# Start-up of the input projection: where the row transposes sit in the first weight chunk, and which engine takes the row sums of squares

A Trainium2 kernel in raw Bass, reviewed for correctness before it was run.

## The reference

~~~python
import math
import jax
import jax.numpy as jnp
from jax import lax
import numpy as np
D_MODEL = 1024
BATCH = 1
SEQ = 512
DEPTH = 1
DEC_BATCH = 1
DEC_SEQ = 256
PAST_LEN = 128
A_HEADS = 4
A_HD = 64
A_VD = 2 * A_HD
A_ROT = A_HD // 4
A_THETA = 500000.0
Q_BLOCK = 128
R_HEADS = 4
R_DK = 64
R_DV = 2 * R_DK
R_CHUNK = 128
R_THETA = 10000.0
N_GROUPS = 4
EXPERTS_PER_GROUP = 8
N_EXPERTS = N_GROUPS * EXPERTS_PER_GROUP
TOP_K = 2
D_EXPERT = 512
EXPERT_BLOCK = 256
EPS = 1e-6
A_QK_W = A_HEADS * 2 * A_HD
A_V_W = A_HEADS * A_VD
R_QK_W = R_HEADS * R_DK
R_V_W = R_HEADS * R_DV
IN_WIDTHS = (A_QK_W, A_QK_W, A_V_W, R_QK_W, R_QK_W, R_V_W, R_V_W, D_MODEL, D_MODEL)
D_IN = sum(IN_WIDTHS)
kernel_name = 'hybrid_diffattn_retention_hmoe'
def rmsnorm(x, g=None):
    xf = x.astype(jnp.float32)
    y = xf * lax.rsqrt(jnp.mean(xf * xf, axis=-1, keepdims=True) + EPS)
    if g is not None:
        y = y * g.astype(jnp.float32)
    return y.astype(x.dtype)
def partial_rotary(x, pos, rot_dim, theta):
    inv = theta ** (-jnp.arange(0, rot_dim, 2, dtype=jnp.float32) / rot_dim)
    ang = pos[:, None] * inv[None, :]
    cos = jnp.cos(ang)
    sin = jnp.sin(ang)
    xf = x.astype(jnp.float32)
    half = rot_dim // 2
    x1 = xf[..., :half]
    x2 = xf[..., half:rot_dim]
    out = jnp.concatenate([x1 * cos - x2 * sin, x2 * cos + x1 * sin, xf[..., rot_dim:]], axis=-1)
    return out.astype(x.dtype)
def diff_attention(q, k, v, lam, subln_g, lam_init):
    B, S = q.shape[0], q.shape[1]
    pos = jnp.arange(S, dtype=jnp.float32)
    q = partial_rotary(jnp.transpose(q, (0, 2, 3, 1, 4)), pos, A_ROT, A_THETA)
    k = partial_rotary(jnp.transpose(k, (0, 2, 3, 1, 4)), pos, A_ROT, A_THETA)
    v = jnp.transpose(v, (0, 2, 1, 3))
    nb = S // Q_BLOCK
    qb = jnp.moveaxis(q.reshape(B, A_HEADS, 2, nb, Q_BLOCK, A_HD), 3, 0)
    scale = A_HD ** -0.5
    def one_block(qblk):
        s = jnp.einsum('bhcqd,bhckd->bhcqk', qblk, k, preferred_element_type=jnp.float32) * scale
        p = jax.nn.softmax(s, axis=-1)
        a = p[:, :, 0] - lam * p[:, :, 1]
        return jnp.einsum('bhqk,bhkv->bhqv', a.astype(v.dtype), v)
    o = lax.map(one_block, qb)
    o = jnp.transpose(o, (1, 0, 3, 2, 4)).reshape(B, S, A_HEADS, A_VD)
    o = rmsnorm(o, subln_g) * (1.0 - lam_init)
    return o.reshape(B, S, A_V_W)
def _decay_scan(u, decay, reverse):
    def step(state, u_i):
        return decay * state + u_i, state
    _, states = lax.scan(step, jnp.zeros_like(u[:, :, 0]), jnp.moveaxis(u, 2, 0), reverse=reverse)
    return jnp.moveaxis(states, 0, 2)
def retention(q, k, v, decay_f, decay_b):
    B, S = q.shape[0], q.shape[1]
    C = R_CHUNK
    n = S // C
    f32 = jnp.float32
    pos = jnp.arange(S, dtype=f32)
    qf = partial_rotary(jnp.transpose(q, (0, 2, 1, 3)).astype(f32), pos, R_DK, R_THETA)
    kf = partial_rotary(jnp.transpose(k, (0, 2, 1, 3)).astype(f32), pos, R_DK, R_THETA) * (R_DK ** -0.5)
    vf = jnp.transpose(v, (0, 2, 1, 3)).astype(f32)
    qc = qf.reshape(B, R_HEADS, n, C, R_DK)
    kc = kf.reshape(B, R_HEADS, n, C, R_DK)
    vc = vf.reshape(B, R_HEADS, n, C, R_DV)
    lgf = -jnp.exp(decay_f.astype(f32))[:, None]
    lgb = -jnp.exp(decay_b.astype(f32))[:, None]
    idx = jnp.arange(C, dtype=f32)
    rel = idx[:, None] - idx[None, :]
    mask = (jnp.where(rel >= 0, jnp.exp(lgf[:, :, None] * jnp.maximum(rel, 0.0)), 0.0)
            + jnp.where(rel < 0, jnp.exp(lgb[:, :, None] * jnp.maximum(-rel, 0.0)), 0.0))
    s = jnp.einsum('bhncd,bhnmd->bhncm', qc, kc) * mask[None, :, None]
    y = jnp.einsum('bhncm,bhnmv->bhncv', s, vc)
    uf = jnp.einsum('bhncd,bhncv->bhndv', kc * jnp.exp(lgf * (C - 1 - idx))[None, :, None, :, None], vc)
    sf = _decay_scan(uf, jnp.exp(lgf * C)[:, :, None], reverse=False)
    y = y + jnp.einsum('bhncd,bhndv->bhncv', qc * jnp.exp(lgf * (idx + 1))[None, :, None, :, None], sf)
    ub = jnp.einsum('bhncd,bhncv->bhndv', kc * jnp.exp(lgb * idx)[None, :, None, :, None], vc)
    sb = _decay_scan(ub, jnp.exp(lgb * C)[:, :, None], reverse=True)
    y = y + jnp.einsum('bhncd,bhndv->bhncv', qc * jnp.exp(lgb * (C - idx))[None, :, None, :, None], sb)
    y = rmsnorm(y.reshape(B, R_HEADS, S, R_DV))
    return jnp.transpose(y, (0, 2, 1, 3)).reshape(B, S, R_V_W).astype(v.dtype)
def token_mixer(xn, w_in, lam_q1, lam_k1, lam_q2, lam_k2, subln_g, ret_decay_f, ret_decay_b,
                w_pa, w_pb, w_out, lam_init):
    B, S, _ = xn.shape
    f32 = jnp.float32
    z = jnp.einsum('bsd,de->bse', xn, w_in)
    qa, ka, va, qr, kr, vr, gr, ga, gb = jnp.split(z, np.cumsum(IN_WIDTHS)[:-1].tolist(), axis=-1)
    lam = (jnp.exp(jnp.sum(lam_q1.astype(f32) * lam_k1.astype(f32)))
           - jnp.exp(jnp.sum(lam_q2.astype(f32) * lam_k2.astype(f32))) + lam_init)
    oa = diff_attention(qa.reshape(B, S, A_HEADS, 2, A_HD), ka.reshape(B, S, A_HEADS, 2, A_HD),
                        va.reshape(B, S, A_HEADS, A_VD), lam, subln_g, lam_init)
    ob = retention(qr.reshape(B, S, R_HEADS, R_DK), kr.reshape(B, S, R_HEADS, R_DK),
                   vr.reshape(B, S, R_HEADS, R_DV), ret_decay_f, ret_decay_b)
    ob = jax.nn.silu(gr) * ob
    merged = jax.nn.sigmoid(ga) * (oa @ w_pa) + jax.nn.sigmoid(gb) * (ob @ w_pb)
    return merged @ w_out
def hier_moe(xn, w_rg, b_rg, w_re, b_re, w1, w3, w2):
    B, S, D = xn.shape
    f32 = jnp.float32
    xt = xn.reshape(-1, D)
    T = xt.shape[0]
    lg = jnp.einsum('td,dg->tg', xt, w_rg, preferred_element_type=f32) + b_rg.astype(f32)
    pg_top, g_sel = lax.top_k(jax.nn.softmax(lg, axis=-1), 1)
    le = jnp.einsum('td,gde->tge', xt, w_re, preferred_element_type=f32) + b_re.astype(f32)
    le = jnp.take_along_axis(le, g_sel[:, :, None], axis=1)[:, 0]
    pe_top, e_sel = lax.top_k(jax.nn.softmax(le, axis=-1), TOP_K)
    gate = pg_top * pe_top / jnp.sum(pe_top, axis=-1, keepdims=True)
    expert_id = (g_sel * EXPERTS_PER_GROUP + e_sel).reshape(-1)
    A = T * TOP_K
    tok = jnp.repeat(jnp.arange(T, dtype=jnp.int32), TOP_K)
    g_flat = gate.reshape(-1)
    order = jnp.argsort(expert_id)
    e_s = expert_id[order]
    tok_s = tok[order]
    g_s = g_flat[order]
    counts = jnp.bincount(expert_id, length=N_EXPERTS)
    start = jnp.cumsum(counts) - counts
    padded = (counts + EXPERT_BLOCK - 1) // EXPERT_BLOCK * EXPERT_BLOCK
    pend = jnp.cumsum(padded)
    pstart = pend - padded
    dest = pstart[e_s] + (jnp.arange(A, dtype=jnp.int32) - start[e_s])
    n_blocks = -(-A // EXPERT_BLOCK) + N_EXPERTS
    P = n_blocks * EXPERT_BLOCK
    slot_tok = jnp.zeros((P,), jnp.int32).at[dest].set(tok_s)
    slot_gate = jnp.zeros((P,), f32).at[dest].set(g_s)
    block_start = jnp.arange(n_blocks, dtype=pend.dtype) * EXPERT_BLOCK
    block_expert = jnp.minimum(jnp.searchsorted(pend, block_start, side='right'), N_EXPERTS - 1)
    def run_block(args):
        toks, gts, e = args
        xb = xt[toks]
        h = jax.nn.silu(xb @ w1[e]) * (xb @ w3[e])
        return (h @ w2[e]) * gts[:, None].astype(xt.dtype)
    yb = lax.map(run_block, (slot_tok.reshape(n_blocks, EXPERT_BLOCK),
                             slot_gate.reshape(n_blocks, EXPERT_BLOCK), block_expert))
    out = jnp.zeros_like(xt).at[slot_tok].add(yb.reshape(P, D))
    return out.reshape(B, S, D)
def trunk(x, attn_norm_g, w_in, lam_q1, lam_k1, lam_q2, lam_k2, subln_g, ret_decay_f, ret_decay_b,
          w_pa, w_pb, w_out, ffn_norm_g, w_rg, b_rg, w_re, b_re, w1, w3, w2, final_norm_g):
    for l in range(DEPTH):
        lam_init = 0.8 - 0.6 * math.exp(-0.3 * l)
        x = x + token_mixer(rmsnorm(x, attn_norm_g[l]), w_in[l], lam_q1[l], lam_k1[l], lam_q2[l],
                            lam_k2[l], subln_g[l], ret_decay_f[l], ret_decay_b[l], w_pa[l], w_pb[l],
                            w_out[l], lam_init)
        x = x + hier_moe(rmsnorm(x, ffn_norm_g[l]), w_rg[l], b_rg[l], w_re[l], b_re[l],
                         w1[l], w3[l], w2[l])
    return rmsnorm(x, final_norm_g)
def setup_inputs(seed: int = 0) -> dict:
    key = jax.random.key(seed)
    ks = jax.random.split(key, 24)
    f32 = jnp.float32
    def nrm(k, shape, scale):
        return jax.random.normal(k, shape, f32) * scale
    base_decay = jnp.log(-jnp.log1p(-(2.0 ** (-5.0 - jnp.arange(R_HEADS, dtype=f32)))))
    return {
        'x_prompt': nrm(ks[0], (BATCH, SEQ, D_MODEL), 1.0),
        'x_sample': nrm(ks[1], (DEC_BATCH, DEC_SEQ, D_MODEL), 1.0),
        'attn_norm_g': 1.0 + nrm(ks[2], (DEPTH, D_MODEL), 0.02),
        'w_in': nrm(ks[3], (DEPTH, D_MODEL, D_IN), D_MODEL ** -0.5),
        'lam_q1': nrm(ks[4], (DEPTH, A_HD), 0.1),
        'lam_k1': nrm(ks[5], (DEPTH, A_HD), 0.1),
        'lam_q2': nrm(ks[6], (DEPTH, A_HD), 0.1),
        'lam_k2': nrm(ks[7], (DEPTH, A_HD), 0.1),
        'subln_g': 1.0 + nrm(ks[8], (DEPTH, A_VD), 0.02),
        'ret_decay_f': base_decay[None, :] + nrm(ks[9], (DEPTH, R_HEADS), 0.05),
        'ret_decay_b': base_decay[None, :] + nrm(ks[10], (DEPTH, R_HEADS), 0.05),
        'w_pa': nrm(ks[11], (DEPTH, A_V_W, D_MODEL), A_V_W ** -0.5),
        'w_pb': nrm(ks[12], (DEPTH, R_V_W, D_MODEL), R_V_W ** -0.5),
        'w_out': nrm(ks[13], (DEPTH, D_MODEL, D_MODEL), D_MODEL ** -0.5),
        'ffn_norm_g': 1.0 + nrm(ks[14], (DEPTH, D_MODEL), 0.02),
        'w_rg': nrm(ks[15], (DEPTH, D_MODEL, N_GROUPS), D_MODEL ** -0.5),
        'b_rg': nrm(ks[16], (DEPTH, N_GROUPS), 0.01),
        'w_re': nrm(ks[17], (DEPTH, N_GROUPS, D_MODEL, EXPERTS_PER_GROUP), D_MODEL ** -0.5),
        'b_re': nrm(ks[18], (DEPTH, N_GROUPS, EXPERTS_PER_GROUP), 0.01),
        'w1': nrm(ks[19], (DEPTH, N_EXPERTS, D_MODEL, D_EXPERT), D_MODEL ** -0.5),
        'w3': nrm(ks[20], (DEPTH, N_EXPERTS, D_MODEL, D_EXPERT), D_MODEL ** -0.5),
        'w2': nrm(ks[21], (DEPTH, N_EXPERTS, D_EXPERT, D_MODEL), D_EXPERT ** -0.5),
        'final_norm_g': 1.0 + nrm(ks[22], (D_MODEL,), 0.02),
    }
def reference(x_prompt, x_sample, attn_norm_g, w_in, lam_q1, lam_k1, lam_q2, lam_k2, subln_g,
              ret_decay_f, ret_decay_b, w_pa, w_pb, w_out, ffn_norm_g, w_rg, b_rg, w_re, b_re,
              w1, w3, w2, final_norm_g):
    y_prompt = trunk(x_prompt, attn_norm_g, w_in, lam_q1, lam_k1, lam_q2, lam_k2, subln_g,
                     ret_decay_f, ret_decay_b, w_pa, w_pb, w_out, ffn_norm_g, w_rg, b_rg, w_re,
                     b_re, w1, w3, w2, final_norm_g)
    y_sample = trunk(x_sample, attn_norm_g, w_in, lam_q1, lam_k1, lam_q2, lam_k2, subln_g,
                     ret_decay_f, ret_decay_b, w_pa, w_pb, w_out, ffn_norm_g, w_rg, b_rg, w_re,
                     b_re, w1, w3, w2, final_norm_g)
    return (y_prompt, y_sample)
_drawn_inputs = setup_inputs
def setup_inputs(seed=0):
    import zlib
    import numpy as np
    out = dict(_drawn_inputs(seed))
    spreads = {}
    factors = {'subln_g': 2.948,
     'b_rg': 15.713,
     'b_re': 7.74,
     'final_norm_g': 22.544,
     'ffn_norm_g': 2.703}
    for name, (base, spread) in spreads.items():
        noise = np.random.default_rng([zlib.crc32(name.encode()), seed]).standard_normal(out[name].shape)
        drawn = base * np.exp(spread * noise) if base else spread * noise
        out[name] = jnp.asarray(drawn.astype(out[name].dtype))
    for name, factor in factors.items():
        out[name] = (out[name] * factor).astype(out[name].dtype)
    return out
~~~

## The kernel before

This version passed the check below.

Parts that the change does not touch are left out, as marked.

~~~python
from contextlib import ExitStack
import concourse.bass as bass
from concourse import mybir
F32 = mybir.dt.float32
F32R = mybir.dt.float32r
I32 = mybir.dt.int32
U32 = mybir.dt.uint32
ALU = mybir.AluOpType
ACT = mybir.ActivationFunctionType
AX = mybir.AxisListType
P = 128
D = 1024
KC = D // P
SEQS = (512, 256)
T = sum(SEQS)
NT = T // P
H = 4
HD = 64
VD = 128
D_IN = 5120
NCH = D_IN // 512
C_Q, C_V, C_R, C_VR, C_GR, C_GA, C_GB = 0, 1024, 1536, 2048, 2560, 3072, 4096
NG, EPG = 4, 8
NE = NG * EPG
FF = 512
CAP = 128
MAXB = T // CAP
NOV = (2 * T) // (CAP + 1)
NB = NE + NOV
QR = CAP // 4
EPS = 1e-6
LAM_INIT = 0.8 - 0.6
KB = 1024
RELW = 7 * P
PIECE = 2048
RAWS = 6
HLS = 4
ZP = 2 * NCH
PP = 8
PRE = ZP + PP
P_HI = (3, 0, 1, 2)
P_LO = (0, 1, 2, 3)
# ... lines 43 to 49 left out
NCST = _n
# ... lines 51 to 77 left out
def hybrid_layer(nc, A):
    ctx = ExitStack()
    base = (nc.sbuf_base + 63) // 64 * 64
    RAW_O, HL_O, D_O, E_O = 0, 48 * KB, 112 * KB, 160 * KB
# ... lines 82 to 93 left out
    CST_O = E_O
    cst = at("cst", CST_O, [P, NCST])
    W_O = CST_O + (NCST * 4 + 63) // 64 * 64
# ... lines 97 to 104 left out
    gn1 = small("gn1", [P, KC])
    ssq = small("ssq", [P, 32])
    rstd = small("rstd", [P, 32])
    rs_a = small("rs_a", [P, 32])
# ... lines 109 to 125 left out
    F_O = off[0]
    FREE = 212800 - F_O
    assert FREE >= 36 * KB + 2400, FREE
    xin = at("xin", F_O, [P, NT, D])
    zst = [at(f"zst{s}", F_O + 24 * KB + s * 2 * KB, [P, 512]) for s in range(4)]
    junk = at("junk", F_O + 32 * KB, [P, D])
    sqx = [at(f"sqx{s}", F_O + (24 + 4 * s) * KB, [P, D]) for s in range(2)]
    zrow = at("zrow", F_O + 36 * KB, [P, 256])
    lamr = at("lamr", F_O + 36 * KB, [P, 4, HD])
# ... lines 135 to 176 left out
    XT_O = D_O
# ... lines 178 to 191 left out
    ps = [ctx.enter_context(nc.psum_tensor(f"ps{i}", [P, 512], F32)) for i in range(8)]
# ... lines 193 to 196 left out
    z_d = nc.dram_tensor("z_scratch", [T, D_IN], F32, kind="Internal").ap()
    xn_d = nc.dram_tensor("xn_scratch", [T, D], F32, kind="Internal").ap()
    y_d = nc.dram_tensor("y_scratch", [NB * CAP, D], F32, kind="Internal").ap()
    def sem(name):
        return ctx.enter_context(nc.semaphore(name))
    with ctx:
        s_cst = sem("s_cst")
        s_par = sem("s_par")
        s_x = [sem(f"s_xt{t}") for t in range(NT)]
        s_sqv = sem("s_sqv")
        s_raw = [sem(f"s_raw{s}") for s in range(RAWS)]
# ... lines 208 to 210 left out
        s_pe = sem("s_pe")
        s_sq = sem("s_sq")
        s_dv = sem("s_dv")
        s_rstd1 = sem("s_rstd1")
# ... lines 215 to 319 left out
        ZEROS = [(q, e, e + 8) for q in range(1, 4) for e in range(0, NE, 8)] + [(q, NE, NB) for q in range(4)]
        NZ = len(ZEROS)
        O_BANK = ((2, 3, 2, 3), (5, 7, 4, 6))
# ... lines 323 to 328 left out
        SEQ_NT = (4, 2)
        ITS = [(s, h, qt) for s in range(2) for h in range(H) for qt in range(SEQ_NT[s])]
        def rotary(eng, link, v, half, cs, sn, tmp):
# ... lines 332 to 339 left out
            eng.tensor_tensor(x1, r[0], r[1], ALU.subtract)
            link(eng.tensor_tensor(x2_, r[2], r[3], ALU.add))
        @block.sync
        def _(sp):
            for t in range(2):
                sp.dma_start(xin[:, t, :], x_tiles[t]).then_inc(s_x[t], 16)
            sp.dma_start(cst[:, :], A["consts"]).then_inc(s_cst, 16)
            sp.dma_start(gn1[:, :], A["attn_norm_g"][0].rearrange("(p c) -> p c", c=KC)).then_inc(s_par, 16)
# ... lines 348 to 357 left out
            for t in range(2, NT):
                sp.dma_start(xin[:, t, :], x_tiles[t]).then_inc(s_x[t], 16)
                if t == 3:
                    z_piece(0, 1)
# ... lines 362 to 442 left out
            def e_pieces(b, e):
                for j in range(6):
                    if not isinstance(b, int):
                        rest_done(sp, b - 1, j)
                    src = e_w[("w1", "w3", "w2")[j // 2]][bass.ds(e, 1), :, (j % 2) * PIECE:(j % 2 + 1) * PIECE]
                    sp.dma_start(raw[j][:, :], src[0]).then_inc(s_raw[j], 16)
            sp.wait_ge(s_lo, PRE)
            e_pieces(0, 0)
            with sp.Fori(1, NE) as b:
                e_pieces(b, b)
            sp.wait_ge(s_nb, 1)
            nb = sp.value_load(nbi[0:1, 0:1], min_val=NE, max_val=NB)
            with sp.If(nb > NE):
                with sp.Fori(NE, nb) as b:
                    e = sp.value_load(nbi[0:1, bass.ds(b - (NE - 1), 1)], min_val=0, max_val=NE - 1)
                    e_pieces(b, e)
            sp.wait_ge(s_md, 1)
            sp.dma_start(gf[:, :], A["final_norm_g"].rearrange("(a n) -> a n", a=1).partition_broadcast(P)[:, 0, :]).then_inc(s_gf, 16)
            for t in range(NT):
                if t < NT - 2:
                    sp.wait_ge(s_yf, t + 1)
                else:
                    sp.wait_ge(s_yl, t - NT + 3)
                sp.dma_start(o_tiles[t], yo[t][:, :]).then_inc(s_out, 16)
            sp.wait_ge(s_out, 16 * NT)
        @block.tensor
        def _(pe):
            def split_mm(out, ah, al, bh, bl, first, last):
                pe.matmul(out, ah, bh, start=first, stop=False)
                pe.matmul(out, ah, bl, start=False, stop=False)
                return pe.matmul(out, al, bh, start=False, stop=last)
            def input_columns(t):
                pe.wait_ge(s_xs, t + 1)
                for j in range(2):
                    n = 2 * t + j
                    if n >= 4:
                        pe.wait_ge(s_ntc, n - 3)
                    for c in range(4):
                        mm = pe.transpose(ps[4 + n % 4][:, c * P:(c + 1) * P],
                                          xin[:, t, 4 * j + c::KC], ident)
                    mm.then_inc(s_nT, 1)
            pe.wait_ge(s_cst, 16)
            input_columns(0)
            input_columns(1)
            def z_chunk(i, m):
                for t in range(NT):
                    if isinstance(i, int) and m == 0:
                        if 1 <= t < NT - 1:
                            input_columns(t + 1)
                        pe.wait_ge(s_nth, 2 * t + 2)
                        pe.wait_ge(s_ntl, 2 * t + 2)
                    bank = ps[(6 * m + t) % 4]
                    n = 12 * i + 6 * m + t
                    if not (isinstance(i, int) and i == 0 and 6 * m + t < 4):
                        pe.wait_ge(s_zev, n - 3)
                    for j in range(2):
                        s = 2 * m + j
                        if t == 0:
                            pe.wait_ge(s_lo, 4 * i + (s + 1))
                        for k in range(4):
                            c = 4 * j + k
                            mm = split_mm(bank[:, :], xTh[:, c, t * P:(t + 1) * P], xTl[:, c, t * P:(t + 1) * P],
                                          whi[s][:, k * 512:(k + 1) * 512], wlo[s][:, k * 512:(k + 1) * 512],
                                          c == 0, c == KC - 1)
                        if t == NT - 1 and j == 0:
                            mm.then_inc(s_pe, 1)
                    mm.then_inc(s_zmm, 1)
            z_chunk(0, 0)
            z_chunk(0, 1)
            with pe.Fori(1, NCH // 2) as i:
                z_chunk(i, 0)
                z_chunk(i, 1)
            def to_columns(s):
                for g in range(12):
                    G = 12 * s + g
                    if g == 0:
                        pe.wait_ge((s_rotv, s_rotp)[s], 1)
                    if g >= 2:
                        pe.wait_ge(s_qTc, G - 1)
                    for t in range(SEQ_NT[s]):
                        src = zqk[s][:, t, g * P:(g + 1) * P] if g < 8 else zr[s][:, t, (g - 8) * P:(g - 7) * P]
                        mm = pe.transpose(ps[4 + 2 * (g % 2)][:, t * P:(t + 1) * P], src, ident)
                    mm.then_inc(s_qT, 1)
            def outputs_to_columns(s, b, h):
                O = 8 * s + 4 * b + h
                pe.wait_ge((s_on, s_ony)[b], 4 * s + h + 1)
                if O == 0:
                    pe.wait_ge(s_ex, 16)
                elif O == 8:
                    pe.wait_ge(s_oc, 24)
                    pe.wait_ge(s_ryc, 8)
                    pe.wait_ge(s_aTc, 24)
                    pe.wait_ge(s_rm, 24)
                elif s == 0 and O >= 2:
                    pe.wait_ge(s_oTl, O - 1)
                elif O >= 12:
                    pe.wait_ge(s_oTl, O - 3)
                for t in range(SEQ_NT[s]):
                    mm = pe.transpose(ps[O_BANK[s][h]][:, t * P:(t + 1) * P],
                                      (oun, yun)[b][s][:, t, h * VD:(h + 1) * VD], ident)
                mm.then_inc(s_oT, 1)
            def attend(s, i0):
                nt = SEQ_NT[s]
                S = nt * P
                i1 = i0 + H * nt
                def scores(n):
                    _, h, qt = ITS[n]
                    if n >= 2:
                        pe.wait_ge(s_ex, n - 1)
                    for c in range(2):
                        rows = slice(c * HD, (c + 1) * HD)
                        out = ps[2 * (n % 2) + c][:, 0:S] if s == 0 else ps[n % 2][:, c * S:(c + 1) * S]
                        mm = pe.matmul(out, qkT[rows, 0, h, qt * P:(qt + 1) * P],
                                       qkT[rows, 1, h, 0:S], start=True, stop=True)
                        if s == 1 and c == 0:
                            mm.then_inc(s_sc0, 1)
                            pe.wait_ge(s_sc0, n - i0 + 1)
# ... lines 560 to 577 left out
                def ret_values(n):
                    _, h, kt = ITS[n]
                    pe.wait_ge(s_rm, n + 1)
                    if kt == 0 and 4 * s + h >= 1:
                        pe.wait_ge(s_ryc, 4 * s + h)
                    for qt in range(nt):
                        mm = pe.matmul(ps[7][:, qt * VD:(qt + 1) * VD], smk[n % 2][:, qt * P:(qt + 1) * P],
                                       zvr[s][:, kt, h * VD:(h + 1) * VD], start=(kt == 0 and qt == 0),
                                       stop=(kt == nt - 1 and qt == nt - 1), skip_group_check=True)
                    mm.then_inc(s_ry, 1)
                pe.wait_ge(s_qTc, 12 * (s + 1))
# ... lines 589 to 664 left out
            for t in range(NT):
# ... lines 666 to 668 left out
                for n in range(2):
                    if t >= 1:
                        pe.wait_ge(s_x2, 2 * t + n - 1)
                    for j in range(2):
# ... lines 673 to 675 left out
                        for k in range(4):
                            c = 4 * j + k
                            mm = split_mm(ps[6 + n][:, :], mTh[t % 2][:, c, :], mTl[t % 2][:, c, :],
                                          whi[P_HI[p]][:, k * 512:(k + 1) * 512],
                                          wlo[P_LO[p]][:, k * 512:(k + 1) * 512],
                                          c == 0, c == KC - 1)
                        if t == NT - 1 and j == 0:
                            mm.then_inc(s_pe, 1)
                    mm.then_inc(s_w, 1)
                    if t >= 1 and n == 0:
                        route_columns(t - 1)
                if t >= 1:
# ... lines 688 to 728 left out
                if not last:
                    x_to_columns(b + 1, 1)
                pe.wait_ge(s_hTh, b + 1)
                pe.wait_ge(s_yc, 2 * b + 2)
                for j in range(2):
                    q = 4 + j
                    rest_done(pe, b, q)
                    parts = [(k, n, slice(k * D + n * 512, k * D + n * 512 + 512)) for k in range(2) for n in range(2)]
                    for k, n, w in parts:
                        c = 2 * j + k
                        pe.matmul(ps[6 + n][:, :], hTh[:, c, :], ehi[q][:, w], start=(c == 0), stop=False)
                        pe.matmul(ps[6 + n][:, :], hTh[:, c, :], elo[q][:, w], start=False, stop=False)
                    if j == 0:
                        pe.wait_ge(s_hTl, b + 1)
                    for k, n, w in parts:
                        c = 2 * j + k
                        mm = pe.matmul(ps[6 + n][:, :], hTl[:, c, :], ehi[q][:, w], start=False, stop=(c == 3))
                    if j == 0:
                        mm.then_inc(s_pe, 1)
                mm.then_inc(s_y, 1)
            x_to_columns(0, 0)
            x_to_columns(0, 1)
            pe.sem_inc(s_h1, 2)
            pe.sem_inc(s_hT, 1)
            pe.sem_inc(s_y, 1)
            with pe.Fori(0, nb - 1) as b:
                e_block(b, last=False)
            e_block(nb - 1, last=True)
        @block.scalar
        def _(act):
            def hi_piece(slot_raw, use, slot, freed=None):
                act.wait_ge(s_raw[slot_raw], 16 * use)
                if freed is not None:
                    act.wait_ge(*freed)
                act.activation(ehi[slot][:, :], raw[slot_raw][:, :], ACT.Copy).then_inc(s_hi, 1)
            act.wait_ge(s_lame, 1)
            act.activation(lamv[:, 2:4], lamv[:, 0:2], ACT.Exp).then_inc(s_lame, 1)
            act.activation(decay[:, :], decay[:, :], ACT.Exp).then_inc(s_decay, 1)
            def square_row(t):
                act.wait_ge(s_x[t], 16)
                if t:
                    act.wait_ge(s_sq, t // 2)
                act.activation(sqx[0][:, :], xin[:, t, :], ACT.Square, accum_out=ssq[:, t:t + 1]).then_inc(s_sq, 1)
            def scale_row(t):
                act.mul(xin[:, t, :], xin[:, t, :], rstd[:, t:t + 1]).then_inc(s_xs, 1)
            def input_hi(t):
                for n in (2 * t, 2 * t + 1):
                    act.wait_ge(s_ntc, n + 1)
                    act.activation(xTh[:, 4 * (n % 2):4 * (n % 2) + 4, t * P:(t + 1) * P],
                                   junk[:, (n % 2) * 512:(n % 2 + 1) * 512].rearrange("p (c k) -> p c k", k=P),
                                   ACT.Copy).then_inc(s_nth, 1)
            square_row(0)
            act.wait_ge(s_rstd1, 1)
            scale_row(0)
            scale_row(1)
            hi_piece(0, 1, 0)
            input_hi(0)
            hi_piece(1, 1, 1)
            input_hi(1)
            square_row(2)
            square_row(4)
            act.wait_ge(s_rstd1, 2)
            scale_row(2)
            scale_row(3)
            input_hi(2)
            scale_row(4)
            input_hi(3)
            scale_row(5)
            input_hi(4)
            input_hi(5)
            def z_out(i, m, t):
                n = 12 * i + 6 * m + t
                k = (6 * m + t) % 4
                act.wait_ge(s_zmm, n + 1)
                if not (isinstance(i, int) and i == 0 and 6 * m + t < 4):
                    act.wait_ge(s_zst[k], 48 * i + 16 * ((6 * m + t) // 4))
                act.activation(zst[k][:, :], ps[k][:, :], ACT.Copy).then_inc(s_zev, 1)
            def z_step(i, last=False):
                first = isinstance(i, int) and i == 0
                for m in range(2):
                    for t in range(NT):
                        z_out(i, m, t)
                        if t in (0, 2):
                            j = t // 2
                            if m == 0:
                                hi_piece(2 + j, i + 1, 2 + j,
                                         None if first else (s_zmm, 12 * i) if j else (s_pe, 2 * i))
                            elif not last:
                                hi_piece(j, i + 2, j, (s_zmm, 12 * i + 6) if j else (s_pe, 2 * i + 1))
            z_step(0)
            with act.Fori(1, NCH // 2 - 1) as i:
                z_step(i)
            act.wait_ge(s_warg, 1)
            act.activation(wdec[:, :, :], wdec[:, :, :], ACT.Exp).then_inc(s_wexp, 1)
            z_step(NCH // 2 - 1, last=True)
            act.wait_ge(s_gsub, 1)
            def columns_out(s):
                S = SEQ_NT[s] * P
                for g in range(12):
                    act.wait_ge(s_qT, 12 * s + g + 1)
                    if s == 0 and g == 0:
                        act.wait_ge(s_zmm, NCH * NT)
                    dst = qkT[:, g // 4, g % 4, 0:S] if g < 8 else rqkT[:, (g - 8) // 2, g % 2, 0:S]
                    act.activation(dst, ps[4 + 2 * (g % 2)][:, 0:S], ACT.Copy).then_inc(s_qTc, 1)
            n_sq = [0]
            def square(src, col):
                q = n_sq[0]
                n_sq[0] += 1
                if q >= 4:
                    act.wait_ge(s_osq, q - 3)
                act.activation(sqj[:, q % 4, :], src, ACT.Square, accum_out=ssq[:, col:col + 1]).then_inc(s_osq, 1)
            def attend(s, i0):
                nt = SEQ_NT[s]
                S = nt * P
                i1 = i0 + H * nt
                def exps(n):
# ... lines 845 to 847 left out
                    for c in range(2):
                        src = ps[2 * (n % 2) + c][:, 0:S] if s == 0 else ps[n % 2][:, c * S:(c + 1) * S]
                        e = act.activation(prob[n % 2][:, c, 0:S], src, ACT.Exp,
                                           bias=nm[:, n % 2, c:c + 1], scale=HD ** -0.5,
                                           accum_out=sume[:, n % 2, c:c + 1])
                    e.then_inc(s_ex, 1)
                def squares(n):
# ... lines 855 to 862 left out
                for n in range(i0, i1):
                    if n + 1 < i1:
                        exps(n + 1)
                    if n == 2:
                        for q in range(2):
                            act.wait_ge(s_zlv[q], 16 * 3)
                            act.activation(silu[q][:, :, :], zgr[q][:, :, :], ACT.Sigmoid).then_inc(s_sg, 1)
                    if s == 1 and n < i0 + H:
                        normalise(0, n - i0)
                    if n >= i0 + 2:
# ... lines 873 to 876 left out
                    act.activation(attT[n % 2][:, 0:S], ps[4][:, 0:S], ACT.Copy).then_inc(s_aTc, 1)
                    if s == 1 and n > i0:
                        columns_hi(0, n - i0 - 1)
                    if s == 1 and n == i0 + 4:
                        act.wait_ge(s_o, 16)
                        act.wait_ge(s_ry, 16)
# ... lines 883 to 893 left out
            def columns_hi(s, q):
# ... lines 895 to 897 left out
                act.activation(oTh[b][:, h, cols], ps[O_BANK[s][h]][:, 0:SEQ_NT[s] * P], ACT.Copy,
                               scale=gsub[:, 0:1] if b == 0 else 1.0).then_inc(s_oTh, 1)
            columns_out(0)
            attend(0, 0)
# ... lines 902 to 948 left out
            for t in range(NT):
# ... lines 950 to 954 left out
                if t >= 2:
                    act.wait_ge(s_rst[t % 2], 16 * (t // 2))
                    act.wait_ge(s_rTm, 2 * (t - 1))
                act.activation(rrow[t % 2][:, :], x2[:, t, :], ACT.Square, accum_out=ssq[:, t:t + 1]).then_inc(s_sq2, 1)
            route_copy(NT - 1)
            for j in range(6):
# ... lines 961 to 1004 left out
            for t in range(NT):
                act.wait_ge(s_c2, t + 1)
                if t >= 2:
                    act.wait_ge(s_sq3, t - 1)
                act.activation(fj[t % 2][:, :], x2[:, t, :], ACT.Square, accum_out=ssq[:, t:t + 1]).then_inc(s_sq3, 1)
                if t >= 3 and t % 2 == 1:
                    act.wait_ge(s_rstd3, t // 2)
                    for u in (t - 3, t - 2):
                        act.mul(yo[u][:, :], x2[:, u, :], rstd[:, u:u + 1]).then_inc(s_ym, 1)
        @block.vector
        def _(dve):
            n_link = [0]
            def link(ins):
                n_link[0] += 1
                ins.then_inc(s_dv, 1)
                dve.wait_ge(s_dv, n_link[0])
            def lo_piece(slot_raw, slot, q, slot_hi=None):
                dve.wait_ge(s_hi, q)
                hi = ehi[slot if slot_hi is None else slot_hi]
                dve.tensor_tensor(elo[slot][:, :], raw[slot_raw][:, :], hi[:, :].bitcast(F32),
                                  ALU.subtract).then_inc(s_lo, 1)
            def rsqrt(c0, c1, n_mean, link):
                v, y, a = ssq[:, c0:c1], rstd[:, c0:c1], rs_a[:, c0:c1]
                link(dve.tensor_scalar(v, v, 1.0 / n_mean, EPS, ALU.mult, ALU.add))
                link(dve.tensor_scalar(a.bitcast(I32), v.bitcast(I32), 1, None, ALU.arith_shift_right))
                link(dve.tensor_scalar(y.bitcast(I32), a.bitcast(I32), -1.0, float(0x5f3759df), ALU.mult, ALU.add))
                for _ in range(3):
                    link(dve.scalar_tensor_tensor(out=a, in0=y, scalar=-0.5, in1=y, op0=ALU.mult, op1=ALU.mult))
                    link(dve.tensor_tensor(a, a, v, ALU.mult))
                    link(dve.scalar_tensor_tensor(out=y, in0=a, scalar=1.5, in1=y, op0=ALU.add, op1=ALU.mult))
            dve.wait_ge(s_par, 16 * 8)
            for k in range(2):
                link(dve.tensor_tensor_reduce(out=lamr[:, 2 * k, :], in0=lamr[:, 2 * k, :], in1=lamr[:, 2 * k + 1, :],
                                              scale=1.0, scalar=0.0, op0=ALU.mult, op1=ALU.add,
                                              accum_out=lamv[:, k:k + 1]))
            dve.sem_inc(s_lame, 1)
            dve.wait_ge(s_lame, 2)
            link(dve.tensor_tensor(lamv[:, 0:1], lamv[:, 3:4], lamv[:, 2:3], ALU.subtract))
            link(dve.tensor_scalar(lamv[:, 0:1], lamv[:, 0:1], -LAM_INIT, None, ALU.add))
            link(dve.tensor_scalar(gsub[:, :], gsub[:, :], 1.0 - LAM_INIT, None, ALU.mult))
            dve.sem_inc(s_gsub, 1)
            dve.wait_ge(s_decay, 1)
            link(dve.tensor_scalar(decay[:, 0:4], decay[:, 0:4], -1.0, None, ALU.mult))
            def square_row(t):
                dve.wait_ge(s_x[t], 16)
                link(dve.tensor_tensor_reduce(out=sqx[1][:, :], in0=xin[:, t, :], in1=xin[:, t, :], scale=1.0, scalar=0.0,
                                              op0=ALU.mult, op1=ALU.add, accum_out=ssq[:, t:t + 1]))
            square_row(1)
            dve.wait_ge(s_sq, 1)
            rsqrt(0, 2, D, link)
            dve.sem_inc(s_rstd1, 1)
            def half_columns(n):
                return junk[:, n % 2 * 512:(n % 2 + 1) * 512].rearrange("p (c k) -> p c k", k=P)
            def input_gain(n):
                dve.wait_ge(s_nT, n + 1)
                if n >= 2:
                    dve.wait_ge(s_ntl, n - 1)
                    dve.wait_ge(s_nth, n - 1)
                dve.tensor_tensor(half_columns(n), ps[4 + n % 4][:, :].rearrange("p (c k) -> p c k", k=P),
                                  gn1[:, 4 * (n % 2):4 * (n % 2) + 4].unsqueeze(2).to_broadcast([P, 4, P]),
                                  ALU.mult).then_inc(s_ntc, 1)
            def input_columns(t):
                input_gain(2 * t)
                input_gain(2 * t + 1)
                for n in (2 * t, 2 * t + 1):
                    dve.wait_ge(s_nth, n + 1)
                    sl = (slice(None), slice(4 * (n % 2), 4 * (n % 2) + 4), slice(t * P, (t + 1) * P))
                    dve.tensor_tensor(xTl[sl], half_columns(n), xTh[sl].bitcast(F32), ALU.subtract).then_inc(s_ntl, 1)
            lo_piece(0, 0, 1)
            input_columns(0)
            lo_piece(1, 1, 2)
            input_columns(1)
            square_row(3)
            square_row(5)
            dve.wait_ge(s_sq, NT // 2)
            rsqrt(2, NT, D, link)
            dve.sem_inc(s_rstd1, 1)
            for t in range(2, NT):
                input_columns(t)
            for j in range(2, 4):
                lo_piece(j, j, j + 1)
            def z_lo(i):
                for j in range(4):
                    lo_piece(j, j, 4 * i + (j + 1))
            for h in range(H):
                link(dve.tensor_scalar(wdec[:, h, :], C("rel"), 0.0, decay[:, h:h + 1], ALU.max, ALU.mult))
                link(dve.tensor_scalar(junk[:, 0:RELW], C("rel"), 0.0, decay[:, 4 + h:5 + h], ALU.min, ALU.mult))
                link(dve.tensor_tensor(wdec[:, h, :], wdec[:, h, :], junk[:, 0:RELW], ALU.add))
            dve.sem_inc(s_warg, 1)
            with dve.Fori(1, NCH // 2 - 1) as i:
                z_lo(i)
            z_lo(NCH // 2 - 1)
            dve.wait_ge(s_zlq[0], 32)
            for t in range(4):
                v = zqk[0][:, t, :].rearrange("p (g d) -> p g d", d=HD)
                rotary(dve, link, v, 8, C("cosA")[:, t * 8:(t + 1) * 8], C("sinA")[:, t * 8:(t + 1) * 8], rt_v)
                for k in range(2):
                    v = zr[0][:, t, k * 256:(k + 1) * 256].rearrange("p (g d) -> p g d", d=HD)
                    rotary(dve, link, v, 32, C("cosR")[:, t * 32:(t + 1) * 32], C("sinR")[:, t * 32:(t + 1) * 32],
                           rt_v)
            dve.sem_inc(s_rotv, 1)
            def attend(s, i0):
                nt = SEQ_NT[s]
                S = nt * P
                i1 = i0 + H * nt
                def maxes(n):
                    b = 2 * (n % 2)
                    dve.wait_ge(s_sc, n + 1)
                    if s == 0:
                        dve.tensor_reduce(mx[:, n % 2, 0:1], ps[b][:, 0:S], AX.X, ALU.max)
                        link(dve.tensor_reduce(mx[:, n % 2, 1:2], ps[b + 1][:, 0:S], AX.X, ALU.max))
                    else:
                        link(dve.tensor_reduce(mx[:, n % 2, :], ps[n % 2][:, 0:2 * S].rearrange("p (c k) -> p c k", c=2),
                                               AX.X, ALU.max))
                    dve.tensor_scalar(nm[:, n % 2, :], mx[:, n % 2, :], -HD ** -0.5, None,
                                      ALU.mult).then_inc(s_mx, 1)
                def weights(n):
# ... lines 1122 to 1128 left out
                    dve.scalar_tensor_tensor(out=att[n % 2][:, 0:S], in0=prob[n % 2][:, 1, 0:S],
                                             scalar=rc[:, n % 2, 1:2], in1=prob[n % 2][:, 0, 0:S],
                                             op0=ALU.mult, op1=ALU.add).then_inc(s_a, 1)
                def decayed(n):
                    _, h, kt = ITS[n]
# ... lines 1134 to 1151 left out
                for n in range(i0, i1):
                    if s == 1 and n + 1 < i1:
                        maxes(n + 1)
                    weights(n)
                    if s == 0 and n + 1 < i1:
                        maxes(n + 1)
                    decayed(n)
# ... lines 1159 to 1205 left out
            for n in range(4 * NT):
# ... lines 1207 to 1214 left out
                else:
# ... lines 1216 to 1218 left out
                    dve.wait_ge(s_pm, n + 1)
                    dve.tensor_tensor(dst, dst, prd[k % 2][:, :], ALU.add).then_inc(s_mgd, 1)
                if n in (1, 3):
                    for h in range(H):
# ... lines 1223 to 1238 left out
            def route_logits(t):
                dve.wait_ge(s_lg, t + 1)
                dve.tensor_tensor(lg[:, t, :], ps[2][:, 0:NG + NE], brt[:, :], ALU.add).then_inc(s_rx, 1)
            merged_lo(0)
            merge_lo(6)
            merge_lo(7)
            for t in range(NT):
# ... lines 1246 to 1248 left out
                for n in range(2):
                    dve.wait_ge(s_w, 2 * t + n + 1)
                    dve.tensor_tensor(x2[:, t, n * 512:(n + 1) * 512], ps[6 + n][:, :],
                                      xres[:, n * 512:(n + 1) * 512], ALU.add).then_inc(s_x2, 1)
                dve.wait_ge(s_sq2, t + 1)
                rsqrt(t, t + 1, D, link)
# ... lines 1255 to 1260 left out
            def choose(a, b):
# ... lines 1262 to 1275 left out
                link(dve.tensor_tensor(g[:, 3, :, :], g[:, 2, :, :], b4(v[:, 1, :]), ALU.is_equal))
                link(dve.tensor_scalar(g[:, 3, :, :], g[:, 3, :, :], -1.0, BIG, ALU.add, ALU.mult))
                link(dve.tensor_tensor(sel[:, a:b, :].rearrange("p t (g e) -> p t g e", e=EPG),
                                       lg[:, a:b, NG:].rearrange("p t (g e) -> p t g e", e=EPG),
                                       g[:, 3, :, :].unsqueeze(3).to_broadcast([P, nt, NG, EPG]), ALU.add))
                def pick(out, top):
                    vals, t = sel[:, a:b, :], t1[:, a:b, :]
# ... lines 1283 to 1288 left out
                link(dve.scalar_tensor_tensor(out=sel[:, a:b, :], in0=A1[:, a:b, :], scalar=-BIG, in1=sel[:, a:b, :],
                                              op0=ALU.mult, op1=ALU.add))
                pick(A2[:, a:b, :], v[:, 6, :])
                link(dve.tensor_tensor(Ab[:, a:b, :], A1[:, a:b, :], A2[:, a:b, :], ALU.add))
            BIG = 1.0e30
            choose(0, NT - 1)
# ... lines 1295 to 1304 left out
            link(dve.tensor_tensor(over, cnt.unsqueeze(2).to_broadcast([P, NE, MAXB - 1]),
                                   C("thr").unsqueeze(1).to_broadcast([P, NE, MAXB - 1]), ALU.is_gt))
            link(dve.tensor_reduce(nov[:, :], over, AX.X, ALU.add))
            more = bt[0:1, 0:NE * 3].rearrange("p (e j) -> p e j", j=3)
            link(dve.tensor_tensor(more, cnt[0:1, :].unsqueeze(2).to_broadcast([1, NE, 3]),
                                   C("quart")[0:1, :].unsqueeze(1).to_broadcast([1, NE, 3]), ALU.is_gt))
            link(dve.tensor_reduce(bts[:, 0:NE], more, AX.X, ALU.add))
            dve.tensor_copy(quarters[:, 0:NE], bts[:, 0:NE])
            Z0 = NE // 2
            link(dve.tensor_copy(run[:, 0, Z0:], nov[:, :]))
            a, d = 0, 1
            while d < NE:
                link(dve.tensor_tensor(run[:, 1 - a, Z0:], run[:, a, Z0:], run[:, a, Z0 - d:Z0 + NE - d], ALU.add))
                a, d = 1 - a, 2 * d
            incl = run[:, a, Z0:]
            link(dve.tensor_tensor(ovb[:, :], incl, nov[:, :], ALU.subtract))
            link(dve.tensor_scalar(ovb[:, :], ovb[:, :], float(CAP), float((NE - 1) * CAP), ALU.mult, ALU.add))
            link(dve.tensor_tensor(ovb[:, :], ovb[:, :], C("e128"), ALU.subtract))
            rank = ps[3][:, 0:NT * NE].rearrange("p (t e) -> p t e", e=NE)
            link(dve.scalar_tensor_tensor(out=t1[:, :, :], in0=rank, scalar=float(CAP),
                                          in1=ovb[:, :].unsqueeze(1).to_broadcast([P, NT, NE]),
                                          op0=ALU.is_ge, op1=ALU.mult))
            link(dve.tensor_tensor(t1[:, :, :], t1[:, :, :], rank, ALU.add))
            link(dve.tensor_tensor(t1[:, :, :], t1[:, :, :], C("e128").unsqueeze(1).to_broadcast([P, NT, NE]), ALU.add))
            for k, Ak in enumerate((A1, A2)):
                link(dve.tensor_tensor(t2[:, :, :], t1[:, :, :], Ak[:, :, :], ALU.mult))
                link(dve.tensor_reduce(slotf[:, k, :], t2[:, :, :], AX.X, ALU.add))
            link(dve.tensor_copy(sloti[:, :, :], slotf[:, :, :]))
            bp = bt[:, 0:4 * NT].bitcast(U32).rearrange("p (a k t) -> p a k t", a=2, k=2)
# ... lines 1334 to 1345 left out
            link(dve.tensor_tensor(bto, run[0:1, a, Z0:].unsqueeze(1).to_broadcast([1, NOV, NE]),
                                   C("iota")[0:1, 0:NOV].unsqueeze(2).to_broadcast([1, NOV, NE]), ALU.is_le))
            link(dve.tensor_reduce(bts[:, 0:NOV], bto, AX.X, ALU.add))
            link(dve.tensor_scalar(nbi[:, 1:1 + NOV], bts[:, 0:NOV], float(NE - 1), None, ALU.min))
            link(dve.tensor_scalar(nbi[:, 0:1], run[0:1, a, Z0 + NE - 1:Z0 + NE], float(NE), None, ALU.add))
            dve.wait_ge(s_tbm, 2 * NT)
            link(dve.tensor_copy(idxt[:, :], ps[4][:, 0:NB + 1]))
            dve.sem_inc(s_nb, 1)
            dve.wait_ge(s_re, 3)
            link(dve.tensor_reduce(v6[:, 7, :], gq[:, 1, :, :], AX.X, ALU.add))
            link(dve.tensor_scalar(v6[:, 8, :], v6[:, 3, :], 1.0, None, ALU.add))
            link(dve.tensor_tensor(v6[:, 7, :], v6[:, 7, :], v6[:, 8, :], ALU.mult))
            link(dve.reciprocal(gates[:, 0, :], v6[:, 7, :]))
# ... lines 1359 to 1404 left out
            for t in range(NT):
                dve.wait_ge(s_g1[t], 32)
                link(dve.scalar_tensor_tensor(out=x2[:, t, :], in0=ya[t][0][:, :], scalar=gates[:, 0, t:t + 1],
                                              in1=x2[:, t, :], op0=ALU.mult, op1=ALU.add))
                dve.scalar_tensor_tensor(out=x2[:, t, :], in0=ya[t][1][:, :], scalar=gates[:, 1, t:t + 1],
                                         in1=x2[:, t, :], op0=ALU.mult, op1=ALU.add).then_inc(s_c2, 1)
                if t >= 2 and t % 2 == 0:
                    last_norm(t - 2)
            dve.wait_ge(s_gf, 16)
            last_norm(NT - 2)
        @block.gpsimd
        def _(pool):
# ... lines 1417 to 1467 left out
            def gather(b):
                pool.tensor_copy(idxb[:, :], idxt[:, bass.ds(b, 1)]).then_inc(s_ic, 1)
                pool.wait_ge(s_ic, b + 1)
                pool.sem_inc(s_idx, 1)
                if isinstance(b, int) and b == 0:
                    rows_in(CAP)
                else:
# ... lines 1475 to 1508 left out
_INS = ['x_prompt', 'x_sample', 'attn_norm_g', 'w_in', 'lam_q1', 'lam_k1', 'lam_q2', 'lam_k2', 'subln_g',
        'ret_decay_f', 'ret_decay_b', 'w_pa', 'w_pb', 'w_out', 'ffn_norm_g', 'w_rg', 'b_rg', 'w_re', 'b_re',
        'w1', 'w3', 'w2', 'final_norm_g']
_OUTS = [('y_prompt', (1, 512, D)), ('y_sample', (1, 256, D))]
def kernel(**inputs):
# ... lines 1514 to 1519 left out
    for name in _INS + ["consts"]:
        a = constants() if name == "consts" else _np.ascontiguousarray(inputs[name])
        arrays[f"in_{name}"] = a
        aps[name] = nc.dram_tensor(f"in_{name}", a.shape, _mybir.dt.from_np(a.dtype), kind="ExternalInput").ap()
    for name, shape in _OUTS:
        aps[name] = nc.dram_tensor(f"out_{name}", shape, _mybir.dt.float32, kind="ExternalOutput").ap()
# ... lines 1526 to 1529 left out
~~~

## The change

The change aims to shorten the start of the layer. The Tensor engine issues the transposes of row tile t+1 between the two weight pieces of tile t, so that they hide inside a running accumulation instead of standing ahead of it. The sums of squares of rows 2 to 5 are now all on the Scalar engine, in the gaps where it would wait for columns. This frees the Vector engine to go straight from the columns of tile 1 to the second reciprocal square root.

~~~diff
--- before.py
+++ after.py
@@ -486,10 +486,8 @@
             input_columns(1)
             def z_chunk(i, m):
                 for t in range(NT):
                     if isinstance(i, int) and m == 0:
-                        if 1 <= t < NT - 1:
-                            input_columns(t + 1)
                         pe.wait_ge(s_nth, 2 * t + 2)
                         pe.wait_ge(s_ntl, 2 * t + 2)
                     bank = ps[(6 * m + t) % 4]
                     n = 12 * i + 6 * m + t
@@ -505,8 +503,10 @@
                                           whi[s][:, k * 512:(k + 1) * 512], wlo[s][:, k * 512:(k + 1) * 512],
                                           c == 0, c == KC - 1)
                         if t == NT - 1 and j == 0:
                             mm.then_inc(s_pe, 1)
+                        if isinstance(i, int) and m == 0 and j == 0 and 1 <= t < NT - 1:
+                            input_columns(t + 1)
                     mm.then_inc(s_zmm, 1)
             z_chunk(0, 0)
             z_chunk(0, 1)
             with pe.Fori(1, NCH // 2) as i:
@@ -766,9 +766,9 @@
             act.activation(decay[:, :], decay[:, :], ACT.Exp).then_inc(s_decay, 1)
             def square_row(t):
                 act.wait_ge(s_x[t], 16)
                 if t:
-                    act.wait_ge(s_sq, t // 2)
+                    act.wait_ge(s_sq, t - 1)
                 act.activation(sqx[0][:, :], xin[:, t, :], ACT.Square, accum_out=ssq[:, t:t + 1]).then_inc(s_sq, 1)
             def scale_row(t):
                 act.mul(xin[:, t, :], xin[:, t, :], rstd[:, t:t + 1]).then_inc(s_xs, 1)
             def input_hi(t):
@@ -781,13 +781,15 @@
             act.wait_ge(s_rstd1, 1)
             scale_row(0)
             scale_row(1)
             hi_piece(0, 1, 0)
+            square_row(2)
+            square_row(3)
             input_hi(0)
             hi_piece(1, 1, 1)
+            square_row(4)
+            square_row(5)
             input_hi(1)
-            square_row(2)
-            square_row(4)
             act.wait_ge(s_rstd1, 2)
             scale_row(2)
             scale_row(3)
             input_hi(2)
@@ -1044,13 +1046,11 @@
             link(dve.tensor_scalar(gsub[:, :], gsub[:, :], 1.0 - LAM_INIT, None, ALU.mult))
             dve.sem_inc(s_gsub, 1)
             dve.wait_ge(s_decay, 1)
             link(dve.tensor_scalar(decay[:, 0:4], decay[:, 0:4], -1.0, None, ALU.mult))
-            def square_row(t):
-                dve.wait_ge(s_x[t], 16)
-                link(dve.tensor_tensor_reduce(out=sqx[1][:, :], in0=xin[:, t, :], in1=xin[:, t, :], scale=1.0, scalar=0.0,
-                                              op0=ALU.mult, op1=ALU.add, accum_out=ssq[:, t:t + 1]))
-            square_row(1)
+            dve.wait_ge(s_x[1], 16)
+            link(dve.tensor_tensor_reduce(out=sqx[1][:, :], in0=xin[:, 1, :], in1=xin[:, 1, :], scale=1.0, scalar=0.0,
+                                          op0=ALU.mult, op1=ALU.add, accum_out=ssq[:, 1:2]))
             dve.wait_ge(s_sq, 1)
             rsqrt(0, 2, D, link)
             dve.sem_inc(s_rstd1, 1)
             def half_columns(n):
@@ -1073,11 +1073,9 @@
             lo_piece(0, 0, 1)
             input_columns(0)
             lo_piece(1, 1, 2)
             input_columns(1)
-            square_row(3)
-            square_row(5)
-            dve.wait_ge(s_sq, NT // 2)
+            dve.wait_ge(s_sq, NT - 1)
             rsqrt(2, NT, D, link)
             dve.sem_inc(s_rstd1, 1)
             for t in range(2, NT):
                 input_columns(t)
~~~

## The check

The check is the build for the chip, then a run in the instruction-level simulator with its race detector on. The run must end, and the outputs must be finite and agree with the reference within bounds. The ways it can end:

A. it passes
B. a data race: two accesses to the same memory (SBUF, PSUM or DRAM) that nothing orders, a PSUM bank conflict among them
C. a semaphore race: a wait that different increments can meet, or an increment or clear that is not ordered with a wait and can change what the wait sees
D. deadlock or hang: instructions wait on each other for ever, whether the build finds the cycle, the simulator stops, or the run times out
E. NaN or inf turns up in an output or on the way
F. wrong values: finite, but they differ from the reference by more than the check allows
G. a read of memory that was never written or still holds another tile's data, or an access out of bounds
H. the build refuses the kernel: no space, an operand or instruction that the hardware rules do not allow, or a check of the builder such as low-precision accumulation
I. the chip stops the program with an error

## The review, before the run

**Tensor engine order in `z_chunk(0, 0)` (least trust).** The call `input_columns(t + 1)` used to stand at the top of trip t, ahead of every wait. It now runs after the j = 0 matmuls, so it sits behind the waits on `s_nth` and `s_ntl` and behind the bank wait `pe.wait_ge(s_zev, n - 3)`.

- t = 1: needs `s_nth` and `s_ntl` at 4, which come from tiles 0 and 1. The bank wait is skipped because `6 * m + t < 4`. `input_columns(2)` then needs `s_xs` ≥ 3, which Scalar gives after `s_rstd1` reaches 2. This is safe.
- t = 2: needs 6 and 6, from tile 2, transposed in trip 1. There is no bank wait, and `input_columns(3)` follows. This is safe.
- t = 3: needs 8 and 8, from tile 3, and there is no bank wait. `input_columns(4)` needs `s_xs` ≥ 5, and `scale_row(4)` precedes `input_hi(3)`. This is safe.
- t = 4: needs 10 and 10, from tile 4. Now `6 * m + t` is 4, the exemption ends, and n = 4, so the engine waits for `s_zev` ≥ 1. Only after that come the j = 0 matmuls and `input_columns(5)`.

The only increment of `s_zev` in the code shown is in Scalar's `z_out`. Its first call is in `z_step(0)`, which stands after `input_hi(4)` and `input_hi(5)` in Scalar's program. `input_hi(5)` covers n = 10 and 11 and waits for `s_ntc` ≥ 11.

`s_ntc` reaches 11 through Vector's `input_gain(10)`, which waits for `s_nT` ≥ 11. That eleventh count is the first half of `input_columns(5)` on the Tensor engine, behind the `s_zev` wait.

The cycle is closed. Tensor waits for `s_zev` ≥ 1 (value 0), Scalar waits for `s_ntc` ≥ 11 (value 10), and Vector waits for `s_nT` ≥ 11 (value 10). In the old order `input_columns(5)` was issued before the bank wait of trip 4, so Scalar could pass `input_hi(5)` and evacuate `ps[0]`. Each engine's stream runs its waits in order, so nothing lets the later transposes pass the wait.

**Squares and `s_sq`.** Scalar squares rows 0, 2, 3, 4 and 5, which is five increments. The waits `t - 1` give 1, 2, 3, 4, so each square follows the previous write to `sqx[0]`. Vector's `dve.wait_ge(s_sq, NT - 1)` is 5. The counts agree.

**`sqx` over `zst`.** `sqx[0]` covers `zst[0]` and `zst[1]`; `sqx[1]` covers the other two. Scalar passes `s_rstd1` ≥ 2 before any `z_out`. That value follows all five squares and Vector's row 1, so the reuse is ordered.

**`xin`, `ssq`, `rstd`.** Each square waits for its own `s_x[t]`. `scale_row(2)` and later overwrite `xin` after `s_rstd1` = 2, hence after every square. The `ssq` columns are disjoint, and `rsqrt(0, 2, ...)` finished before Scalar's row 2.

**Scalar's earlier squares.** Rows 4 and 5 before `input_hi(1)` only need input loads, which the visible SP code issues without a compute wait. They do not add a cycle.

**PSUM.** Transposes go to `ps[4 + n % 4]` and the open accumulation is in `ps[0..3]`. Start flags clear only their own bank, so the partial sum between j = 0 and j = 1 survives. The expert block already interleaves groups in `ps[6]` and `ps[7]`. The local `mm` in `input_columns` does not disturb the `mm` that carries `s_zmm`.

**Numerics and shapes.** Row squares on Scalar in place of Vector change only rounding. No shape or index changes.

Chances: A 3%, B 2%, C 1%, D 91%, E 0.5%, F 1%, G 0.5%, H 0.5%, I 0.5%.

Forecast: D

## The result

The version deadlocked.

~~~text
DeadlockException: Deadlock detected!
simulate(): machine quiescent with 37 timeline(s) still parked — deadlock:
  core 0 I-3021: parked on SemWait { wait: SyncWait { sync_type: semaphore, id: 125, ant_name: Some("s_ntc"), wait_mode: sem_ge_imm, wait_value: Some(11), wait_reg: None }, receive_overhead_ns: 8 }
  core 0 I-3023: parked on DeviceAcquire { device: Engine { engine: Activation, component: WAIT_STAGE }, role: OTHER, parts: DeviceParts { mask: 65535, mode: 0 } }
  core 0 I-3025: parked on DeviceAcquire { device: Engine { engine: Activation, component: WAIT_STAGE }, role: OTHER, parts: DeviceParts { mask: 65535, mode: 0 } }
  core 0 I-3027: parked on DeviceAcquire { device: Engine { engine: Activation, component: WAIT_STAGE }, role: OTHER, parts: DeviceParts { mask: 65535, mode: 0 } }
  core 0 I-3029: parked on DeviceAcquire { device: Engine { engine: Activation, component: WAIT_STAGE }, role: OTHER, parts: DeviceParts { mask: 65535, mode: 0 } }
  core 0 I-3031: parked on DeviceAcquire { device: Engine { engine: Activation, component: WAIT_STAGE }, role: OTHER, parts: DeviceParts { mask: 65535, mode: 0 } }
  core 0 I-3033: parked on DeviceAcquire { device: Engine { engine: Activation, component: WAIT_STAGE }, role: OTHER, parts: DeviceParts { mask: 65535, mode: 0 } }
  core 0 I-3035: parked on DeviceAcquire { device: Engine { engine: Activation, component: WAIT_STAGE }, role: OTHER, parts: DeviceParts { mask: 65535, mode: 0 } }
  core 0 I-3037: parked on DeviceAcquire { device: Engine { engine: Activation, component: WAIT_STAGE }, role: OTHER, parts: DeviceParts { mask: 65535, mode: 0 } }
  core 0 I-4038: parked on SemWait { wait: SyncWait { sync_type: semaphore, id: 123, ant_name: Some("s_nT"), wait_mode: sem_ge_imm, wait_value: Some(11), wait_reg: None }, receive_overhead_ns: 11 }
  core 0 I-6002: parked on SemWait { wait: SyncWait { sync_type: semaphore, id: 116, ant_name: Some("s_lo"), wait_mode: sem_ge_reg, wait_value: None, wait_reg: Some("SP_tmp_241") }, receive_overhead_ns: 0 }
  core 0 I-6045: parked on SemWait { wait: SyncWait { sync_type: semaphore, id: 128, ant_name: Some("s_zev"), wait_mode: sem_ge_reg, wait_value: None, wait_reg: Some("Pool_tmp_5485") }, receive_overhead_ns: 8 }
  core 0 I-641: parked on DeviceAcquire { device: Engine { engine: PE, component: WAIT_STAGE }, role: OTHER, parts: DeviceParts { mask: 65535, mode: 0 } }
  core 0 I-641: parked on SemWait { wait: SyncWait { sync_type: semaphore, id: 128, ant_name: Some("s_zev"), wait_mode: sem_ge_imm, wait_value: Some(1), wait_reg: None }, receive_overhead_ns: 29 }
[cut]
~~~

## The repair

A later version passed the same check. Against the failing version:

~~~diff
--- before.py
+++ after.py
@@ -498,20 +498,20 @@
                         if t == 0:
                             pe.wait_ge(s_lo, 4 * i + (s + 1))
                         for k in range(4):
                             c = 4 * j + k
                             mm = split_mm(bank[:, :], xTh[:, c, t * P:(t + 1) * P], xTl[:, c, t * P:(t + 1) * P],
                                           whi[s][:, k * 512:(k + 1) * 512], wlo[s][:, k * 512:(k + 1) * 512],
                                           c == 0, c == KC - 1)
                         if t == NT - 1 and j == 0:
                             mm.then_inc(s_pe, 1)
-                        if isinstance(i, int) and m == 0 and j == 0 and 1 <= t < NT - 1:
-                            input_columns(t + 1)
+                        if isinstance(i, int) and m == 0 and (t, j) in ((1, 0), (2, 0), (3, 0), (3, 1)):
+                            input_columns(t + 1 + j)
                     mm.then_inc(s_zmm, 1)
             z_chunk(0, 0)
             z_chunk(0, 1)
             with pe.Fori(1, NCH // 2) as i:
                 z_chunk(i, 0)
                 z_chunk(i, 1)
             def to_columns(s):
                 for g in range(12):
                     G = 12 * s + g
~~~

## Why

**Where each engine stands in code order.** In `z_chunk(0, 0)` on the Tensor engine, trip t = 4 first waits for `s_nth` and `s_ntl` at 2·4 + 2 = 10. It then has `6 * m + t` = 4, so the exemption `6 * m + t < 4` no longer applies. With n = 4 it executes `pe.wait_ge(s_zev, n - 3)`, a wait for 1. Only after that come the j = 0 matmuls and, by the changed line, `input_columns(t + 1)` for tile 5.

On the Scalar engine `input_hi(5)` comes before `z_step(0)`, whose first `z_out` holds the first increment of `s_zev` in the code shown. Its n = 10 half waits for `s_ntc` ≥ 11.

On the Vector engine `input_gain(10)` begins with `dve.wait_ge(s_nT, n + 1)`, a wait for 11, and only then increments `s_ntc` to 11. The eleventh `s_nT` increment is the first half of `input_columns(5)`.

**The cycle.** Tensor waits for Scalar's first evacuation of `ps[0]`. Scalar waits for Vector's eleventh half of columns. Vector waits for Tensor's transposes of tile 5, which stand behind Tensor's own wait.

The report shows all three waits: `s_zev` with `wait_value: Some(1)` on the PE, `s_ntc` with `Some(11)`, and `s_nT` with `Some(11)`. The Activation WAIT_STAGE entries fit instructions queued behind Scalar's wait.

**Why the earlier version ran.** It called `input_columns(t + 1)` at the top of the trip. Tile 5's transposes were therefore issued before the bank wait of trip 4.

**The repair.** The condition becomes `(t, j) in ((1, 0), (2, 0), (3, 0), (3, 1))` and the call becomes `input_columns(t + 1 + j)`. Tiles 2, 3 and 4 keep their places. Tile 5 moves to the end of trip 3, in front of the first `s_zev` wait.

Its own needs are met there:
- `s_xs` ≥ 6 comes from `scale_row(5)`, which follows `input_hi(3)`. Trip 3 has already waited for that step through `s_nth` ≥ 8.
- For n = 10 and 11 the bank waits ask for `s_ntc` ≥ 7 and 8, which tile 3 supplies.

Vector and Scalar can then finish tile 5, and Scalar reaches `z_out` and raises `s_zev`. This cures the cycle: no wait was dropped or weakened, and the later version passed the check.

**Lines with no part in it.** The moved row squares, the waits `t - 1`, and `dve.wait_ge(s_sq, NT - 1)` stay unchanged in the repair. Scalar's stop at `s_ntc` 11 lies after `act.wait_ge(s_rstd1, 2)`, so those counts had already been met. Moving the transposes of tiles 2 to 4 between the pieces was also harmless.

**Not settled.** The tool prints no current semaphore values; the value 0 for `s_zev` and 10 for the other two are counted from the code. The list is cut. The SP wait on `s_lo` and the Pool wait on `s_zev` look like consequences, but the lines that issue them are not all shown. No run shows what the reordering gains in time.

## On a chip

On a chip the kernel should hang too, until the execution timeout, because the cycle is in the instruction streams and not in a rule of the checker. This rests on the code and on the Trainium skill's page "Debugging Trainium Hangs", which lists an unsatisfiable set of semaphore waits as a cause of kernel hangs; a chip run is not shown.

## The review in hindsight

The review was right, and its deciding step was to trace each trip separately instead of stopping after the first few: "Now `6 * m + t` is 4, the exemption ends, and n = 4, so the engine waits for `s_zev` ≥ 1."

Trips 1 to 3 are safe, and a check of those alone would have cleared the change. The review then placed `z_step(0)` after `input_hi(5)` in Scalar's program and followed `s_ntc` back to `s_nT`. That gave the three waits with the values the tool later printed. It also separated the `s_sq` recount from the fault, and the repair bears this out by leaving those lines as they were.

## What to carry to other kernels

When a producer's instructions are moved later in an engine's stream, list every wait they now stand behind, and for each one ask whether its increment depends on what was moved. Do this for every trip, above all the first trip at which an exemption for fresh buffers ends: here four banks made trips 0 to 3 free of the bank wait, and trip 4 closed the cycle. Correct counts do not help if the increment comes later in its own engine's stream than a wait that needs the moved work.
